# A change to a kernel

A Trainium2 kernel in raw Bass. Each change is traced through the code before it is run; then its result is given, and at the end why.

## The inputs

From the reference program:

~~~python
D_MODEL = 2048
BATCH = 1
SEQ = 256
DEPTH = 1
N_Q_HEADS = 16
N_KV_HEADS = 4
Q_GROUP = N_Q_HEADS // N_KV_HEADS
HEAD_DIM = 128
WINDOW = 128
BLOCK = 128
ATTN_WIDTH = N_Q_HEADS * HEAD_DIM
KV_WIDTH = N_KV_HEADS * HEAD_DIM
SSM_WIDTH = D_MODEL // 2
SSM_GROUP = 16
SSM_GROUPS = SSM_WIDTH // SSM_GROUP
SSM_STATE = 64
DT_MIN = 1e-3
DT_MAX = 1e-1
PEER_HEADS = 8
N_KEYS = 128
N_EXPERTS = N_KEYS * N_KEYS
PEER_QDIM = 256
PEER_HALF = PEER_QDIM // 2
PEER_TOPK = 16
PEER_TOKEN_BLOCK = 128
RMS_EPS = 1e-6
IN_WIDTH = ATTN_WIDTH + 2 * KV_WIDTH + SSM_WIDTH + 2 * D_MODEL
IN_SPLITS = (ATTN_WIDTH, ATTN_WIDTH + KV_WIDTH, ATTN_WIDTH + 2 * KV_WIDTH,
             ATTN_WIDTH + 2 * KV_WIDTH + SSM_WIDTH,
             ATTN_WIDTH + 2 * KV_WIDTH + SSM_WIDTH + D_MODEL)
DEPTH_2 = 2
GRID_W = 64
CTX_LEN = 256
Q_BLOCK = 128
ROPE_THETA = 10000.0
EPS = 1e-6
ALPHA = (2 * DEPTH_2) ** 0.25
BETA = (8 * DEPTH_2) ** -0.25
N_EVEN = (DEPTH_2 + 1) // 2
N_ODD = DEPTH_2 // 2
def setup_inputs(seed=0):
    out = dict(first_inputs(seed))
    for name, value in second_inputs(seed + 1).items():
        if name != "x":
            out[name + "_2"] = value
    return out
def setup_inputs(seed=0):
    import zlib
    import numpy as np
    out = dict(_drawn_inputs(seed))
    spreads = {}
    factors = {'mix_norm_g': 4.524,
     'q_norm_g': 8.0,
     'k_norm_g': 8.0,
     'attn_sink': 5.251,
     'ssm_a_re': 8.0,
     'ssm_b_re': 3.213,
     'ssm_b_im': 3.174,
     'ssm_c_re': 3.206,
     'ssm_c_im': 3.2,
     'ffn_norm_g': 3.051,
     'ctx_2': 8.0,
     'c_ctx_2': 4.546,
     'b_mod_2': 8.0,
     'a_q_norm_2': 8.0,
     'a_w_qb_2': 8.0,
     'a_kv_norm_2': 8.0,
     'a_w_kvb_2': 4.862,
     'c_w_in_2': 3.08,
     'c_q_norm_2': 8.0,
     'c_k_norm_2': 8.0,
     'c_w_out_2': 2.977}
    for name, (base, spread) in spreads.items():
        noise = np.random.default_rng([zlib.crc32(name.encode()), seed]).standard_normal(out[name].shape)
        drawn = base * np.exp(spread * noise) if base else spread * noise
        out[name] = __import__('jax').numpy.asarray(drawn.astype(out[name].dtype))
    for name, factor in factors.items():
        out[name] = (out[name] * factor).astype(out[name].dtype)
    return out
~~~

## The kernel

This version passes the check below. Parts that the changes do not touch are left out, as marked.

~~~python
from contextlib import ExitStack
import concourse.bass as bass
from concourse import mybir
import numpy as np
F32 = mybir.dt.float32
F32R = mybir.dt.float32r
U32 = mybir.dt.uint32
ALU = mybir.AluOpType
ACT = mybir.ActivationFunctionType
AX = mybir.AxisListType.X
P = 128
T = 256
D = 2048
# ... lines 14 to 18 left out
TOPK = 16
PH = 8
SELECT = 8
MLAH = 8
ALPHA = float(4 ** 0.25)
TURN = 6.283185
MAGIC = 12582912.0
NEG = -1e30
LOWEST = -3.4e38
PHASES = [("u", 8), ("v", 4), ("mix", 136), ("gate", 12), ("glu", 16), ("attno", 16),
          ("wout", 16), ("wq", 16),
          ("down0", 64), ("up0", 64), ("down1", 64), ("up1", 64),
          ("lat", 9), ("conv", 32), ("agate", 8), ("mla0", 4), ("mla1", 3), ("aout", 16),
          ("k1", 4), ("v1", 4), ("q1", 16), ("attn1", 16), ("cout", 16)]
D_, M_ = True, False
SLOTS = [(D_, M_, M_), (M_, M_), (D_, M_), (D_, M_), (M_, M_), (D_, M_), (D_, M_), (M_, M_)]
MIXED = {"mix": [t for slot in SLOTS for t in slot]}
MIX = len(MIXED["mix"])
UNITS = 64
G0, N0, A0 = {}, {}, {}
_g = _n = _a = 0
DENSE_AT = []
for _name, _c in PHASES:
    G0[_name], N0[_name], A0[_name] = _g, _n, _a
    _pat = MIXED.get(_name, [True])
    for _t in range(_c):
# ... lines 45 to 51 stand in the diff
VEC, _v = {}, 0
for _name, _c in [("mix_g", 16), ("qg", 1), ("kg", 1), ("sink", 16), ("ffn_g", 16), ("ssm_re", 64),
                  ("ssm_im", 64), ("ssm_ls", 64), ("ssm_d", 8), ("cvec", 32), ("bmod", 96),
                  ("lng", 32), ("lnb", 32), ("convw", 24), ("aqn", 4), ("akvn", 4), ("cqn", 1),
                  ("ckn", 1), ("slope", 16), ("eps", 1), ("halfpi", 1), ("tab", 32)]:
    VEC[_name] = (_v, _c)
    _v += _c
NVEC = (_v + 7) // 8 * 8
CONST = {}
_v = 0
for _name, _c in [("ident", 128), ("ones", 128), ("iota", 128), ("nd", 512), ("rm", 1024),
                  ("rg", 512), ("perm_m", 128), ("perm_g", 128), ("pick", 8)]:
    CONST[_name] = (_v, _c)
    _v += _c
NCONST = _v
def at(c, i, s):
    return c if i is None or s == 0 else i * s + c
class Tile:
    def __init__(self, phase, j, i=None, per=0, dper=None, acc=1, skip=0):
        self.i, self.gs = i, per
        self.ns = per if dper is None else dper
        g0 = G0[phase] + j + skip
        self.slot, self.g0 = g0 % RING, g0
        pat = MIXED.get(phase, [True])
        jd = sum(pat[t % len(pat)] for t in range(j + skip))
        self.n0 = N0[phase] + jd
        self.par = self.n0 % 2
        self.a0 = A0[phase] + (4 * jd if phase.startswith("mla") else jd)
# ... lines 80 to 83 left out
    def bank(self):
        return self.a0 % 4
    def bank_free(self):
        return at(self.a0 // 4 + 1, self.i, self.ns // 4)
    def next(self):
        t = Tile.__new__(Tile)
        t.i, t.gs, t.ns, t.n0 = self.i, self.gs, self.ns, self.n0 + 1
        t.g0 = DENSE_AT[t.n0] if t.n0 < NDENSE else None
        t.slot = t.g0 % RING if t.g0 is not None else None
        t.par = t.n0 % 2
# ... lines 94 to 106 left out
class Loop:
# ... lines 108 to 115 left out
    def __exit__(self, *a):
        if a[0] is None:
# ... lines 118 to 121 left out
def build(nc, stream, vecs, consts, x_in, ctx_in, ssm_b, ssm_c, subkeys, out):
    es = ExitStack()
    with es:
# ... lines 125 to 127 left out
        def place(name, shape, dt, off):
            n = int(np.prod(shape[1:])) * 4
            assert base + off + n <= top, (name, off + n, top - base)
            mem[name] = nc.alloc_sbuf_tensor_at(name, shape, dt, offset=base + off)
            return mem[name]
        K = 1024
# ... lines 134 to 139 left out
        small = place("small", [P, 448], F32, o)
        mods = place("mods", [P, 2, 48, 2], F32, o + 1792)
        Dd = (base + o + 1792 + 768 + 191) // 256 * 256 + 64 - base
        X = place("X", [P, KC, T], F32, Dd)
        h_hi = place("h_hi", [P, KC, T], F32R, Dd + 16 * K)
        h_lo = place("h_lo", [P, KC, T], F32R, Dd + 32 * K)
        qku = place("qku", [P, 28, T], F32, Dd + 48 * K)
        v_tok = place("v_tok", [P, 2, 512], F32, Dd + 76 * K)
        gates = place("gates", [P, 32, T], F32, Dd + 80 * K)
        TA = Dd + 112 * K
        sq = place("sq", [P, 2, 4, T], F32, TA)
        rs = place("rs", [P, 2, T], F32, TA + 8 * K)
        ht = place("ht", [P, KC, T], F32, Dd + 80 * K)
        sq5 = place("sq5", [P, 5, T], F32, TA)
        rq5 = place("rq5", [P, 5, T], F32, TA + 5 * K)
        sco = place("sco", [P, 2, T], F32, TA + 11 * K)
        prt = place("prt", [P, 2, T], F32, TA + 13 * K)
        st = small[:, 16:32]
        cs = small[:, 32:64].rearrange("p (k s) -> p k s", s=2)
        s5_r, s5_fh, s5_fl, s5_kr, s5_ki = (small[:, 64 + 64 * n:128 + 64 * n] for n in range(5))
        s5w = place("s5w", [P, 14, 64], F32, TA + 10 * K)
        b_st = place("b_st", [P, 2, 2, 2, P], F32, Dd + 4 * K)
        c_out = place("c_out", [P, 2, 8, 3, 32], F32, Dd + 8 * K)
        c_st = place("c_st", [P, 2, 8, 32], F32, Dd + 14 * K)
        rot = place("rot", [P, 3, 2, 16, 16], F32, Dd + 80 * K)
        ph = place("ph", [P, 3, 8, 32], F32, Dd + 86 * K)
# ... lines 166 to 173 stand in the diff
        rt = cst[:, _nd:_nd + 512].rearrange("p (a b c) -> p a b c", a=2, b=16)
        ya_hi = place("ya_hi", [P, 8, T], F32R, Dd)
        ya_lo = place("ya_lo", [P, 8, T], F32R, Dd + 8 * K)
        m_lo = place("m_lo", [P, KC, T], F32R, Dd + 48 * K)
        m_hi = place("m_hi", [P, KC, T], F32R, Dd + 96 * K)
        sg = place("sg", [P, 2, 512], F32, Dd + 68 * K)
        HE = P // 2
        ab = place("ab", [P, HE, T], F32, Dd + 48 * K)
        sk = place("sk", [P, 16, P], F32, Dd + 48 * K)
        kt = place("kt", [P, 3, T], F32, TA)
        ix = place("ix", [P, 2, 3, P], F32, TA + 3 * K)
        sv = place("sv", [P, 2, PH, TOPK], F32, TA + 6 * K)
        qs = place("qs", [P, 4, T], F32, TA + 7 * K)
        tv = place("tv", [P, 2, 16, TOPK], F32, TA + 11 * K)
        ti = place("ti", [P, 2, 16, TOPK], F32, TA + 13 * K)
        vv = place("vv", [P, 4, 2, TOPK], F32, TA + 15 * K)
        ii = place("ii", [P, 4, 2, TOPK], U32, TA + 15 * K + 512)
        mt = place("mt", [P, P], F32, TA + 16 * K)
        cand = place("cand", [P, TOPK, TOPK], F32, TA + 7 * K)
        cand2 = place("cand2", [P, TOPK, TOPK], F32, TA + 8 * K)
        eq = place("eq", [P, 2, TOPK, TOPK], F32, TA + 9 * K)
        oh2 = place("oh2", [P, 2, 8, P], F32, TA + 3 * K)
        oh1 = place("oh1", [P, 2, 8, HE], F32, TA + 11 * K)
        wp_hi = place("wp_hi", [P, 2, T], F32R, TA + 3 * K)
        wp_lo = place("wp_lo", [P, 2, T], F32R, TA + 5 * K)
# ... lines 199 to 250 left out
        def C(name, a=0, b=None):
            s, n = CONST[name]
            return cst[:, s + a:s + (n if b is None else b)]
        banks = es.enter_context(nc.psum_tensor("banks", [P, 8, 512], F32))
        def bank(b, n=512, a=0):
            return banks[:, b, a:a + n]
        sems = {}
        def S(name):
            if name not in sems:
                sems[name] = es.enter_context(nc.semaphore(name))
            return sems[name]
        tile_loaded = [S(f"tile_loaded{r}") for r in range(RING)]
        lo_done = [S("lo_done_pool"), S("lo_done_dve")]
        hi_done, mm_done = S("hi_done"), S("mm_done")
        acc_free = [S(f"acc_free{b}") for b in range(4)]
        HALF = BLK // 2
        def hi_split(act, t):
            if t.g0 is None:
                return
            act.wait_ge(tile_loaded[t.slot], t.loaded())
            if t.n0 >= 2:
                act.wait_ge(mm_done, at(DENSE_AT[t.n0 - 2] + 1, t.i, t.gs))
            for h in range(2):
                s = slice(h * HALF, (h + 1) * HALF)
                act.copy(w_hi[:, t.par, s], ring[:, t.slot, s]).then_inc(hi_done, 1)
        def lo_split(eng, t, h):
            if t.g0 is None:
                return
            eng.wait_ge(hi_done, at(2 * t.n0 + 2 - h, t.i, 2 * t.ns))
            s = slice((1 - h) * HALF, (2 - h) * HALF)
            eng.tensor_tensor(w_lo[:, t.par, s], ring[:, t.slot, s], w_hi[:, t.par, s].bitcast(F32),
                              ALU.subtract).then_inc(lo_done[h], 1)
        def wait_weights(pe, t):
# ... lines 284 to 291 stand in the diff
                    before[k]()
                if k == HALF:
                    pe.wait_ge(lo_done[0], at(t.n0 + 1, t.i, t.ns))
                for w, x in ((w_hi, xh), (w_lo, xh), (w_hi, xl)):
                    m = pe.matmul(bank(b, n), w[:, t.par, k], x(k), start=(k == 0 and w is w_hi and x is xh),
                                  stop=(k == BLK - 1 and x is xl))
            m.then_inc(mm_done, 1)
        def xh1(k): return h_hi[:, k]
        def xl1(k): return h_lo[:, k]
        def xm_hi(k): return m_hi[:, k]
        def xm_lo(k): return m_lo[:, k]
        def mix_at(v, n):
            return sum(len(slot) for slot in SLOTS[:v]) + n
        def dense_slot(c0, v):
            return Tile("mix", MIX * c0 + mix_at(v, 0))
        block = es.enter_context(nc.Block())
        @block.sync
        def _(sp):
            for r in range(RING):
                sp.dma_start(ring[:, r], stream[r]).then_inc(tile_loaded[r], 16)
            with sp.Fori(1, NTILES // RING, 1) as i:
                for r in range(RING):
                    sp.wait_ge(mm_done, (i - 1) * RING + (r + 1))
                    sp.dma_start(ring[:, r], stream[i * RING + r]).then_inc(tile_loaded[r], 16)
            for g in range(NTILES // RING * RING, NTILES):
                sp.wait_ge(mm_done, g - RING + 1)
                sp.dma_start(ring[:, g % RING], stream[g]).then_inc(tile_loaded[g % RING], 16)
        @block.scalar
        def _(act):
# ... lines 321 to 342 left out
            def split_hi(src, dst, ready, done, n=4, w=4, b0=0):
                for q in range(n):
                    if ready is not None:
                        act.wait_ge(ready, q + 1 + b0)
                    act.copy(dst[:, w * q:w * q + w], src[:, w * q:w * q + w]).then_inc(done, 1)
            norm_stats(0)
            split_hi(ht, h_hi, S("ht_ready0"), S("h_hi_done0"))
            act.wait_ge(S("ht_ready0"), 4)
            act.dma_start(b_st[:, 0], ssm_b[0]).then_inc(S("b_loaded"), 16)
            act.dma_start(c_st[:], ssm_c[0]).then_inc(S("c_loaded"), 16)
            def tables(c0):
                act.wait_ge(S("phs_ready"), c0 + 1)
                act.activation(tab[c0 % 2][:], ph[:, 0:2], ACT.Sin, scale=TURN).then_inc(S("tab_ready"), 1)
            for j in range(8):
                hi_split(act, Tile("u", j).next())
                if j == 6:
                    tables(0)
            for j in range(4):
                hi_split(act, Tile("v", j).next())
            def mod_out(b):
                act.wait_ge(mm_done, Tile("mix", MIX * (b // 3) + mix_at((1, 4, 7)[b % 3], 1)).done())
                act.copy(mtmp[:], bank(7)).then_inc(S("mod_out"), 1)
            def mod_back(b):
                act.wait_ge(S("mod_turned"), b + 1)
                act.copy(modf[:, 8 * b:8 * b + 8], bank(7, 8)).then_inc(S("mod_read"), 1)
            def mix_out(c0, v):
                t = dense_slot(c0, v)
# ... lines 370 to 379 stand in the diff
            for c0 in range(8):
                if c0 < 7:
                    act.wait_ge(S("bu_done"), 8 * c0 + 1)
                    act.dma_start(b_st[:, 1 - c0 % 2], ssm_b[c0 + 1]).then_inc(S("b_loaded"), 16)
                    act.wait_ge(S("c_made"), c0 + 1)
                    act.dma_start(c_st[:], ssm_c[c0 + 1]).then_inc(S("c_loaded"), 16)
                if c0:
                    mod_back(3 * c0 - 1)
                mix_out(c0, 0)
                hi_split(act, dense_slot(c0, 0).next())
                mod_out(3 * c0)
                mod_back(3 * c0)
                hi_split(act, dense_slot(c0, 2).next())
                if c0:
                    gelu(c0 - 1)
                mix_out(c0, 2)
                mix_out(c0, 3)
                hi_split(act, dense_slot(c0, 3).next())
                if c0 < 7:
                    tables(c0 + 1)
                mod_out(3 * c0 + 1)
                mod_back(3 * c0 + 1)
                hi_split(act, dense_slot(c0, 5).next())
                mix_out(c0, 5)
                mix_out(c0, 6)
                hi_split(act, dense_slot(c0, 6).next())
                mod_out(3 * c0 + 2)
            mod_back(23)
            act.wait_ge(S("rot_ready"), 2 * UNITS)
            act.dma_start(C("nd"), consts[:, _nd:_nd + 512]).then_inc(S("nd_back"), 16)
            gelu(7)
            def squares(g):
                if g:
                    act.wait_ge(S("norm5_done"), g)
                act.activation(sq5[:, 0], qku[:, 16 + g], ACT.Square)
                act.activation(sq5[:, 1:5], qku[:, 4 * g:4 * g + 4], ACT.Square).then_inc(S("sq5_ready"), 1)
# ... lines 416 to 424 left out
            for j in range(12):
                t = Tile("gate", j)
                hi_split(act, t.next())
                if j == 0:
                    act.wait_ge(S("gelu_done"), 8)
                    for q in range(2):
                        act.copy(ya_hi[:, 4 * q:4 * q + 4], qku[:, 20 + 4 * q:24 + 4 * q])\
                            .then_inc(S("ya_hi_done"), 1)
                act.wait_ge(mm_done, t.done())
                act.activation(gates[:, j], bank(t.bank(), T), ACT.Sigmoid).then_inc(acc_free[t.bank()], 1)
# ... lines 435 to 438 left out
            def o_hi(q):
                act.wait_ge(S("o_ready"), 4 * q + 4)
                act.copy(h_hi[:, 4 * q:4 * q + 4], qku[:, 4 * q:4 * q + 4]).then_inc(S("o_hi_done"), 1)
            for h in range(HEADS):
# ... lines 443 to 450 left out
                act.copy(prt[:], bank(6)).then_inc(S("prt_ready"), 1)
                if h % 2:
# ... lines 453 to 457 left out
                    act.activation(sg[:, h // 2 % 2], bank(t.bank()), ACT.Sigmoid).then_inc(S("sg_ready"), 1)
# ... lines 459 to 463 left out
            for j in range(KC):
                hi_split(act, Tile("attno", j).next())
                act.wait_ge(S("merged_ready"), j + 1)
                act.copy(m_hi[:, j], gates[:, j]).then_inc(S("m_hi_done"), 1)
# ... lines 468 to 474 left out
            with act.Fori(0, 4, 1) as i:
                for j in range(4):
# ... lines 477 to 480 left out
                    act.copy(qs[:, j], bank(t.bank(), T)).then_inc(acc_free[t.bank()], 1)
# ... lines 482 to 484 left out
            def up_act(half):
                with act.Fori(0, 16, 1) as i:
                    for j in range(4):
                        hi_split(act, Tile(f"up{half}", j, i, 4).next())
# ... lines 489 to 512 left out
            def mixer_in_hi(n, seqs):
                for q in range(4):
                    act.wait_ge(S("hm_ready"), q + 1 + 4 * n)
                    act.copy(h2_hi[:, 4 * q:4 * q + 4], hm[:, 4 * q:4 * q + 4]).then_inc(S("hm_hi"), 1)
# ... lines 517 to 529 left out
            with act.Fori(0, 8, 1) as i:
# ... lines 531 to 535 left out
                act.copy(cvc[:], bank(tc.bank())).then_inc(S("cvc_ready"), 1)
# ... lines 537 to 546 left out
            for q in range(4):
                act.copy(lh[:, 2 * q:2 * q + 2], lat[:, 2 * q:2 * q + 2]).then_inc(S("lh_done"), 1)
            for hh in range(2):
# ... lines 550 to 562 left out
                for j in range(4):
# ... lines 564 to 576 left out
                    for b in range(2):
                        act.copy(mpt[:, b], bank(b)).then_inc(S("mpt_act"), 1)
            def act_out(name, layer, n):
                act.wait_ge(S("mixed"), 1 + layer)
                src = mx if layer == 0 else q1
                for q in range(4):
                    act.copy(h2_hi[:, 4 * q:4 * q + 4, 0:n], src[:, 4 * q:4 * q + 4]).then_inc(S("mx_hi"), 1)
# ... lines 584 to 649 left out
            for h in range(HEADS):
# ... lines 651 to 658 left out
                act.copy(xt(4, 2), bank(6).rearrange("p (a t) -> p a t", a=2)).then_inc(S("h1pt_act"), 1)
# ... lines 660 to 664 left out
        def _(pool):
# ... lines 666 to 668 left out
            def rotation(u):
# ... lines 670 to 673 left out
                A_ = lambda a: a.unsqueeze(2).to_broadcast([P, 16, 16])
                B_ = lambda a: a.unsqueeze(1).to_broadcast([P, 16, 16])
                if u >= 3:
                    pool.wait_ge(S("pq_ready"), u - 2)
                for f, (p0, p1, p2, p3, op) in enumerate(((ca, cb, sa, sb_, ALU.subtract),
                                                          (sa, cb, ca, sb_, ALU.add))):
# ... lines 680 to 688 left out
            for u in range(UNITS):
# ... lines 690 to 692 left out
                if u + 3 < UNITS:
                    rotation(u + 3)
            for j in range(12):
                lo_split(pool, Tile("gate", j).next(), 0)
# ... lines 697 to 706 left out
            pool.wait_ge(lo_done[1], N0["down0"] + 1)
# ... lines 708 to 714 left out
            def gates_pool(half):
# ... lines 716 to 719 left out
                with pool.Fori(0, 16, 1) as i:
                    for j in range(2):
                        b0 = lambda n: at(2 * 16 * half + j + n, i, 2)
                        ts = bass.ds(i * 16 + 8 * j, 8)
                        gt = kt[:, 2, ts].unsqueeze(2).to_broadcast([P, 8, HE])
# ... lines 725 to 756 left out
        def _(dve):
# ... lines 758 to 771 left out
            L(dve.tensor_scalar(W(8), W(3), MAGIC, MAGIC, ALU.add, ALU.subtract))
            L(dve.tensor_tensor(W(4), W(3), W(8), ALU.subtract))
            L(dve.tensor_scalar(W(9), W(4), 0.25, None, ALU.add))
            L(dve.tensor_scalar(W(8), W(9), MAGIC, MAGIC, ALU.add, ALU.subtract))
            L(dve.tensor_scalar(s5_fh, W(4), MAGIC / 4096, MAGIC / 4096, ALU.add, ALU.subtract))
            L(dve.tensor_tensor(s5_fl, W(4), s5_fh, ALU.subtract))
            dve.tensor_tensor(W(5), W(9), W(8), ALU.subtract).then_inc(S("s5_dve"), 1)
            dve.wait_ge(S("s5_act"), 3)
            L(dve.tensor_tensor(W(8), s5_r, W(7), ALU.mult))
            L(dve.tensor_scalar(W(8), W(8), 1.0, None, ALU.subtract))
# ... lines 782 to 784 left out
            L(dve.tensor_tensor(W(10), W(10), W(11), ALU.add))
# ... lines 786 to 788 left out
            L(dve.tensor_tensor(W(11), W(11), W(12), ALU.add))
# ... lines 790 to 792 left out
            L(dve.tensor_tensor(W(11), W(11), W(12), ALU.subtract))
# ... lines 794 to 801 left out
            def split_lo(src, dst, hi, done_hi, done, n=4, w=4):
                for q in range(n):
                    dve.wait_ge(done_hi, q + 1)
                    s = slice(w * q, w * q + w)
                    dve.tensor_tensor(dst[:, s], src[:, s], hi[:, s].bitcast(F32), ALU.subtract).then_inc(done, 1)
# ... lines 807 to 813 left out
            def cols(a, c0):
                return a[:, 8 * c0:8 * c0 + 8].unsqueeze(2).to_broadcast([P, 8, 32])
            def phases_dve(c0):
                if c0:
                    dve.wait_ge(S("tab_ready"), c0)
                tb = TABV.unsqueeze(1).to_broadcast([P, 8, 32])
                fh, fl = cols(s5_fh, c0), cols(s5_fl, c0)
                L(dve.tensor_tensor(ph[:, 0], fh, tb, ALU.mult))
                L(dve.tensor_scalar(ph[:, 1], ph[:, 0], MAGIC, MAGIC, ALU.add, ALU.subtract))
                L(dve.tensor_tensor(ph[:, 0], ph[:, 0], ph[:, 1], ALU.subtract))
                L(dve.tensor_tensor(ph[:, 1], fl, tb, ALU.mult))
                L(dve.tensor_tensor(ph[:, 0], ph[:, 0], ph[:, 1], ALU.add))
                L(dve.tensor_scalar(ph[:, 1], ph[:, 0], 0.25, None, ALU.add))
                for f in range(2):
                    L(dve.tensor_scalar(ph[:, 2], ph[:, f], MAGIC, MAGIC, ALU.add, ALU.subtract))
                    m = dve.tensor_tensor(ph[:, f], ph[:, f], ph[:, 2], ALU.subtract)
# ... lines 830 to 833 left out
            def coeffs_dve(c0):
# ... lines 835 to 839 left out
                co = c_out[:, c0 % 2]
                L(dve.tensor_tensor(ph[:, 0], c_st[:, 0], kr, ALU.mult))
                L(dve.tensor_tensor(ph[:, 1], c_st[:, 1], ki, ALU.mult))
                L(dve.tensor_tensor(co[:, :, 0], ph[:, 0], ph[:, 1], ALU.subtract))
                L(dve.tensor_tensor(co[:, :, 1], ph[:, 1], ph[:, 0], ALU.subtract))
                L(dve.tensor_tensor(ph[:, 0], c_st[:, 0], ki, ALU.mult))
                L(dve.tensor_tensor(ph[:, 1], c_st[:, 1], kr, ALU.mult))
                L(dve.tensor_tensor(ph[:, 0], ph[:, 0], ph[:, 1], ALU.add))
                dve.tensor_scalar(co[:, :, 2], ph[:, 0], -1.0, None, ALU.mult).then_inc(S("c_made"), 1)
            for j in range(8):
                t = Tile("u", j)
                lo_split(dve, t.next(), 1)
                dve.wait_ge(mm_done, t.done())
                dve.tensor_scalar(qku[:, 20 + j], bank(t.bank(), T), 1.0, None, ALU.mult)\
                    .then_inc(acc_free[t.bank()], 1)
                if j == 4:
                    phases_dve(0)
            for b in range(4):
                dve.wait_ge(acc_free[b], 2)
            dve.sem_inc(S("u_ready"), 1)
            for j in range(4):
                lo_split(dve, Tile("v", j).next(), 1)
                if j == 2:
                    coeffs_dve(0)
            dve.wait_ge(mm_done, Tile("v", 3).done())
            for tt in range(2):
# ... lines 866 to 871 stand in the diff
                r = rot[:, u % 3].rearrange("p f a b -> p f (a b)")
# ... lines 873 to 891 stand in the diff
                dve.wait_ge(S("scanned"), u + 1)
# ... lines 893 to 899 stand in the diff
                dve.wait_ge(S("out_done"), 8 * c0 + 8)
                if c0:
# ... lines 902 to 907 stand in the diff
                c0, v = u // 8, u % 8
                scan(u)
                if v == 1 and c0:
                    y_sum(c0 - 1)
                if u + 1 < UNITS:
                    demod(u + 1)
                remod(u)
                if u + 1 < UNITS:
                    mix_add(u + 1)
                if v in (1, 2, 4, 5, 7):
                    lo_split(dve, dense_slot(c0, (0, 0, 2, 3, 3, 5, 6, 6)[v]).next(), 1)
                if v == 3 and c0 < 7:
                    phases_dve(c0 + 1)
                if v == 6 and c0 < 7:
                    coeffs_dve(c0 + 1)
            y_sum(7)
            def heads_scaled(g):
                dve.wait_ge(S("root5"), g + 1)
                L(dve.reciprocal(rq5[:], rq5[:]))
                dve.scalar_tensor_tensor(qku[:, 16 + g], qku[:, 16 + g], V("kg"), rq5[:, 0], ALU.mult, ALU.mult)
                q = qku[:, 4 * g:4 * g + 4]
                dve.scalar_tensor_tensor(q, q, small[:, 0:1], rq5[:, 1:5], ALU.mult, ALU.mult)\
                    .then_inc(S("qk_ready"), 1)
            for j in range(12):
                lo_split(dve, Tile("gate", j).next(), 1)
                if j == 0:
                    for q in range(2):
                        dve.wait_ge(S("ya_hi_done"), q + 1)
                        dve.tensor_tensor(ya_lo[:, 4 * q:4 * q + 4], qku[:, 20 + 4 * q:24 + 4 * q],
                                          ya_hi[:, 4 * q:4 * q + 4].bitcast(F32), ALU.subtract)\
# ... lines 938 to 940 left out
                if j == 10:
                    dve.wait_ge(S("mod_read"), 24)
                    for layer in range(2):
                        L(dve.tensor_tensor(mods[:, layer], mods[:, layer],
                                            V("bmod", 48 * layer, 48).unsqueeze(2).to_broadcast([P, 48, 2]), ALU.add))
            dve.wait_ge(S("nd_back"), 16)
            def o_read(h):
                dve.wait_ge(S("pv_done"), h + 1)
                dve.tensor_copy(qku[:, h], bank(7, T)).then_inc(S("o_ready"), 1)
            def o_lo(q):
                dve.wait_ge(S("o_hi_done"), q + 1)
                s = slice(4 * q, 4 * q + 4)
                dve.tensor_tensor(h_lo[:, s], qku[:, s], h_hi[:, s].bitcast(F32), ALU.subtract)\
                    .then_inc(S("o_lo_done"), 1)
            for h in range(HEADS):
                t = Tile("glu", h)
                dve.wait_ge(S("scores_done"), h + 1)
                L(dve.scalar_tensor_tensor(sco[:].rearrange("p a t -> p (a t)"), C("nd"), V("slope", h),
                                           bank(4 + h % 2), ALU.mult, ALU.add))
# ... lines 960 to 965 left out
                L(dve.tensor_tensor(st[:, 8:10], st[:, 4:6], st[:, 6:8], ALU.add))
# ... lines 967 to 971 left out
                if h % 2:
# ... lines 973 to 978 left out
                    g = gates[:, 16 + h - 1:16 + h + 1]
# ... lines 980 to 986 left out
            def merged_lo(j):
                dve.wait_ge(S("m_hi_done"), j + 1)
                dve.tensor_tensor(m_lo[:, j], gates[:, j], m_hi[:, j].bitcast(F32), ALU.subtract)\
                    .then_inc(S("m_ready"), 1)
            for j in range(KC):
# ... lines 992 to 996 left out
                dve.tensor_tensor(gates[:, j], gates[:, j], bank(t.bank(), T), ALU.mult)\
                    .then_inc(acc_free[t.bank()], 1)
                dve.wait_ge(acc_free[t.bank()], t.bank_free() + 1)
                dve.tensor_tensor(gates[:, j], gates[:, j], gates[:, 16 + j], ALU.add).then_inc(S("merged_ready"), 1)
# ... lines 1001 to 1004 left out
            with Loop(dve, 4, {}) as i:
                for j in range(4):
# ... lines 1007 to 1010 left out
                    dve.tensor_tensor(x, x, bank(t.bank(), T), ALU.add).then_inc(acc_free[t.bank()], 1)
            dve.wait_ge(mm_done, G0["wq"])
            for b in range(4):
                dve.wait_ge(acc_free[b], 1 + A0["wq"] // 4)
# ... lines 1015 to 1017 left out
            def top16(vals, idx, src, tmp):
                L(dve.max(vals[:, 0:8], src))
                dve.max_index(idx[:, 0:8], vals[:, 0:8], src)
                L(dve.match_replace(tmp, vals[:, 0:8], src, LOWEST))
# ... lines 1022 to 1034 left out
            io16 = C("iota", 0, TOPK).unsqueeze(1).to_broadcast([P, TOPK, TOPK])
            vals, idx = vv[:, 0, 0], ii[:, 0, 0]
            for i in range(PH):
                for tt in range(2):
                    val1, val2, key1, key2 = (a[:, tt, bass.ds(i * 2 + f, 1), :].rearrange("p a k -> p (a k)")
                                      for a in (tv, ti) for f in range(2))
                    rows = lambda a: a.unsqueeze(2).to_broadcast([P, TOPK, TOPK])
                    cols = lambda a: a.unsqueeze(1).to_broadcast([P, TOPK, TOPK])
                    L(dve.tensor_tensor(cand[:], rows(val1), cols(val2), ALU.add))
# ... lines 1044 to 1047 left out
                    for f, kk in ((0, key1), (1, key2)):
                        L(dve.tensor_tensor(eq[:, f], rows(ii[:, 1 + f, 0]), io16, ALU.is_equal))
                        L(dve.tensor_tensor(eq[:, f], eq[:, f], cols(kk), ALU.mult))
                        L(dve.tensor_reduce(vv[:, 1 + f, 0], eq[:, f], AX, ALU.add))
                    L(dve.tensor_scalar(ix[:, tt, 0:2, bass.ds(i * TOPK, TOPK)], vv[:, 1:3, 0], 1.0, None, ALU.mult))
                    L(dve.tensor_scalar(sv[:, tt, i], vals, vals[:, 0:1], None, ALU.subtract))
            dve.sem_inc(S("sel_shifted"), 1)
            dve.wait_ge(S("sel_exp"), 1)
            L(dve.tensor_reduce(mt[:, 0:16], sv[:].rearrange("p a h k -> p (a h) k"), AX, ALU.add))
            L(dve.reciprocal(mt[:, 16:32], mt[:, 0:16]))
            for tt in range(2):
                L(dve.tensor_tensor(ix[:, tt, 2].rearrange("p (h k) -> p h k", k=TOPK), sv[:, tt],
                                    mt[:, 16 + 8 * tt:24 + 8 * tt].unsqueeze(2).to_broadcast([P, PH, TOPK]), ALU.mult))
            dve.sem_inc(S("ix_ready"), 1)
            dve.wait_ge(lo_done[1], N0["down0"] + 4 * SELECT + 1)
# ... lines 1063 to 1073 left out
            def gates_dve(half):
                dve.wait_ge(S("acts_done"), half + 1)
                dve.wait_ge(acc_free[(A0[f"up{half}"] - 1) % 4], (A0[f"up{half}"] - 1) // 4 + 2)
                cnt = lambda b, i, n: at(2 * 16 * half + b + n, i, 4)
                toks = lambda b, i: slice(8 * b, 8 * b + 8) if i is None else bass.ds(i * 32 + 8 * b, 8)
                def onehots(b, i):
                    dve.wait_ge(S("gate_mm"), cnt(b, i, 1))
                    key1 = kt[:, 0, toks(b, i)].unsqueeze(2).to_broadcast([P, 8, HE])
                    io = C("iota", half * HE, half * HE + HE).unsqueeze(1).to_broadcast([P, 8, HE])
                    dve.tensor_tensor(oh1[:, b % 2], key1, io, ALU.is_equal).then_inc(S("oh1_eq"), 1)
                    key2 = kt[:, 1, toks(b, i)].unsqueeze(2).to_broadcast([P, 8, P])
                    io = C("iota").unsqueeze(1).to_broadcast([P, 8, P])
# ... lines 1086 to 1102 left out
            def up_dve(half):
                with Loop(dve, 16, {}) as i:
                    for j in range(4):
                        t = Tile(f"up{half}", j, i, 4)
                        e = lambda n: at(64 * half + j + n, i, 4)
                        dve.wait_ge(mm_done, at(G0[f"up{half}"] + j - 1, i, 4))
# ... lines 1109 to 1111 left out
                        dve.tensor_tensor(wp_lo[:, j % 2], ab[:, i * 4 + j], wp_hi[:, j % 2].bitcast(F32),
                                          ALU.subtract).then_inc(S("wp_ready"), 1)
                        lo_split(dve, t.next(), 1)
                dve.wait_ge(mm_done, G0[f"up{half}"] + 64)
                for b in range(8):
                    x = X[:, 2 * b:2 * b + 2]
                    dve.tensor_tensor(x, x, bank(b).rearrange("p (a t) -> p a t", a=2), ALU.add)\
# ... lines 1119 to 1127 left out
            for layer in range(2):
                L(dve.tensor_scalar(mods[:, layer, 16:32], mods[:, layer, 16:32], 1.0, None, ALU.add))
            dve.wait_ge(S("ctx_loaded"), 16)
            def mixer_in(n, xs):
                for q in range(4):
                    for k in range(4 * q, 4 * q + 4):
                        for s_ in range(2):
                            m = dve.tensor_scalar(hm[:, k, s_ * T:(s_ + 1) * T], xs(k, s_), md(n, 1, k, s_),
                                                  md(n, 0, k, s_), ALU.mult, ALU.add)
                    m.then_inc(S("hm_ready"), 1)
                for q in range(4):
                    s_ = slice(4 * q, 4 * q + 4)
                    dve.wait_ge(S("hm_hi"), q + 1 + 4 * n)
                    dve.tensor_tensor(h2_lo[:, s_], hm[:, s_], h2_hi[:, s_].bitcast(F32), ALU.subtract)\
# ... lines 1142 to 1151 left out
            def rotate(x, swapped, tabs, a, n, scratch):
                L(dve.tensor_tensor(scratch, swapped, C(tabs, a, a + n), ALU.mult))
                L(dve.tensor_tensor(x, x, C(tabs, 0, n), ALU.mult))
                L(dve.tensor_tensor(x, x, scratch, ALU.add))
# ... lines 1156 to 1166 left out
            with Loop(dve, 8, {chain: 6}) as i:
# ... lines 1168 to 1180 left out
                L(dve.scalar_tensor_tensor(a, cvu[:, :, 4:4 + T], w(1), a, ALU.mult, ALU.add))
                L(dve.scalar_tensor_tensor(a, cvu[:, :, 5:5 + T], w(2), a, ALU.mult, ALU.add))
# ... lines 1183 to 1192 left out
            for q in range(4):
                dve.wait_ge(S("lh_done"), q + 1)
                s_ = slice(2 * q, 2 * q + 2)
                dve.tensor_tensor(ll[:, s_], lat[:, s_], lh[:, s_].bitcast(F32), ALU.subtract)\
# ... lines 1197 to 1237 left out
            def dve_out(name, layer, n):
                src = mx if layer == 0 else q1
                for q in range(4):
                    dve.wait_ge(S("mx_hi"), q + 1 + 4 * layer)
                    s_ = slice(4 * q, 4 * q + 4)
                    dve.tensor_tensor(h2_lo[:, s_, 0:n], src[:, s_], h2_hi[:, s_, 0:n].bitcast(F32), ALU.subtract)\
                        .then_inc(S("mx_ready"), 1)
                dve.wait_ge(S("xx_scaled"), 4 + 4 * layer)
                def step(j, i, k):
# ... lines 1247 to 1249 left out
                    for s_ in range(n // T):
                        x = XX[:, k, s_ * T:(s_ + 1) * T]
                        gcol = md(layer, 2, k, s_) if i is None else mdd(layer, 2, k, s_)
                        m = dve.scalar_tensor_tensor(x, bank(t.bank(), T, s_ * T), gcol, x, ALU.mult, ALU.add)
# ... lines 1254 to 1260 left out
                for b in range(4):
                    e = A0[name] + 16 - 4 + b
# ... lines 1263 to 1265 left out
                for q in range(4):
                    x = XX[:, 4 * q:4 * q + 4, 0:n]
                    dve.tensor_tensor(x, x, lnm[:, 0:n].unsqueeze(1).to_broadcast([P, 4, n]), ALU.subtract)\
# ... lines 1269 to 1271 left out
                for q in range(4):
# ... lines 1273 to 1276 left out
                    for k in range(4 * q, 4 * q + 4):
                        x = XX[:, k, 0:n]
                        m = dve.tensor_scalar(x, x, V("lnb", 16 * layer + k), None, ALU.add)
# ... lines 1280 to 1298 left out
            def rope_dve(nrm, swapped, a, b, final):
                L(dve.tensor_tensor(a, swapped, C("rg", T, 2 * T), ALU.mult))
                L(dve.tensor_tensor(b, nrm, C("rg", 0, T), ALU.mult))
                return dve.tensor_tensor(final, a, b, ALU.add)
# ... lines 1303 to 1366 left out
        def _(pe):
# ... lines 1368 to 1376 left out
            with pe.Fori(0, 2, 1) as i:
                for j in range(4):
                    dense(pe, Tile("u", j, i, 4), xh1, xl1)
            def bu(u):
# ... lines 1381 to 1383 left out
                if u >= 2:
                    pe.wait_ge(S("bu_free"), u - 1)
                j, d = v // 2, v % 2
                s_ = slice(32 * j, 32 * j + 32)
                for f in range(2):
                    m = pe.matmul(bank(4 + u % 2, T, f * T), b_st[s_, c0 % 2, d, f], qku[s_, 20 + c0],
                                  start=True, stop=True)
                m.then_inc(S("bu_done"), 1)
            for j in range(4):
                t = Tile("v", j)
                wait_weights(pe, t)
                for tt in range(2):
                    o = Tile("v", tt)
                    if j == 0:
                        pe.wait_ge(acc_free[o.bank()], o.bank_free())
# ... lines 1399 to 1411 left out
                    m = pe.matmul(banks[32 * j:32 * j + 32, 7, :], csp[:, 4 * (q % 4) + j], ring[:, t.slot, 4 * j:4 * j + 4],
                                  start=(q % 4 == 0), stop=(q % 4 == 3))
                m.then_inc(mm_done, 1)
            def mod_turn(b):
                pe.wait_ge(S("mod_out"), b + 1)
                for n in range(4):
                    m = pe.matmul(bank(7, 2, 2 * n), mtmp[:, n * P:(n + 1) * P], C("pick", 0, 2), start=True, stop=True)
                m.then_inc(S("mod_turned"), 1)
            def ssm_out(u):
                c0, v = u // 8, u % 8
                j = v // 2
                pe.wait_ge(S("pq_ready"), u + 1)
                if v == 0 and c0:
                    pe.wait_ge(S("y_ready"), c0)
                for n, (sel, f, z) in enumerate(((0, 0, 0), (2, 0, 1), (2, 1, 0), (1, 1, 1))):
                    m = pe.matmul(banks[32 * j:32 * j + 32, 6, 0:T], c_out[:, c0 % 2, v, sel], pq[:, u % 2, f, z],
                                  start=(v % 2 == 0 and n == 0), stop=(v % 2 == 1 and n == 3))
                m.then_inc(S("out_done"), 1)
            pe.wait_ge(S("csp_ready"), 1)
            q = 0
            for u in range(UNITS):
                c0, v = u // 8, u % 8
                if u + 1 < UNITS:
                    bu(u + 1)
                if v in (0, 2, 5) and q:
                    mod_turn(q // 4 - 1)
# ... lines 1438 to 1454 stand in the diff
                        pe.wait_ge(S("root5"), j // 2)
                    for a in range(2):
                        pe.matmul(bank(4 + a), C("ones"), sq5[:, 1 + 2 * a:3 + 2 * a], start=True, stop=True)
                    pe.matmul(bank(6, T), C("ones"), sq5[:, 0], start=True, stop=True).then_inc(S("norm5_done"), 1)
            def scores(h):
                if h == 0:
                    pe.wait_ge(S("qk_ready"), 4)
                for b in range(2):
                    m = pe.matmul(bank(4 + h % 2, T, b * T), qku[:, h, b * P:(b + 1) * P], qku[:, 16 + h // GROUP],
                                  start=True, stop=True)
                m.then_inc(S("scores_done"), 1)
            def probs_turn(h):
                pe.wait_ge(S("prb_ready"), h + 1)
                for kc in range(2):
                    for b in range(2):
                        m = pe.transpose(bank(6, P, kc * T + b * P), sco[:, b, kc * P:(kc + 1) * P], C("ident"))
                m.then_inc(S("ptr_done"), 1)
            def values(h):
                pe.wait_ge(S("prt_ready"), h + 1)
                if h:
                    pe.wait_ge(S("o_ready"), h)
                for kc in range(2):
                    m = pe.matmul(bank(7, T), v_tok[:, kc, h // GROUP * P:(h // GROUP + 1) * P], prt[:, kc],
                                  start=(kc == 0), stop=(kc == 1))
                m.then_inc(S("pv_done"), 1)
            scores(0)
            pe.wait_ge(S("ya_ready"), 2)
            for h in range(HEADS):
                t = Tile("glu", h)
                wait_weights(pe, t)
                pe.wait_ge(acc_free[t.bank()], t.bank_free())
# ... lines 1486 to 1501 left out
            for j in range(KC):
                dense(pe, Tile("attno", j), xh1, xl1, before={4 * n: o_wait(n + 1) for n in range(4)} if j == 0 else {})
            for j in range(4):
                dense(pe, Tile("wout", j), xm_hi, xm_lo,
                      before={4 * n: m_wait(4 * n + 4) for n in range(4)} if j == 0 else {})
            with pe.Fori(0, 3, 1) as i:
                for j in range(4):
                    dense(pe, Tile("wout", j, i, 4, skip=4), xm_hi, xm_lo)
# ... lines 1510 to 1513 left out
            def sub_scores(j, i):
                pe.wait_ge(acc_free[Tile("wq", j).bank()], at(A0["wq"] // 4 + (A0["wq"] % 4 + j) // 4 + 2, i, 1))
# ... lines 1516 to 1523 left out
            with pe.Fori(0, 4, 1) as i:
                for j in range(4):
                    dense(pe, Tile("wq", j, i, 4), xh1, xl1)
# ... lines 1527 to 1529 left out
            with pe.Fori(0, 16, 1) as i:
                for j in range(4):
                    dense(pe, Tile("down0", j, i, 4), xh1, xl1)
# ... lines 1533 to 1549 left out
            def up_pe(half):
                pe.wait_ge(S("gates_in"), 32 * (half + 1))
                for b in range(4):
                    a = A0[f"up{half}"] + b
                    pe.wait_ge(acc_free[a % 4], a // 4 + 1)
                def tile(j, i, first):
                    t = Tile(f"up{half}", j, i, 4, skip=0 if first else 4)
# ... lines 1557 to 1572 left out
            with pe.Fori(0, 16, 1) as i:
                for j in range(4):
                    dense(pe, Tile("down1", j, i, 4), xh1, xl1)
# ... lines 1576 to 1581 left out
            for j in range(9):
                dense(pe, Tile("lat", j), xh2, xl2, N2)
# ... lines 1584 to 1589 left out
            with pe.Fori(0, 8, 1) as i:
                for j in range(4):
                    dense(pe, Tile("conv", j, i, 4), xh2, xl2, N2)
            with pe.Fori(0, 2, 1) as i:
                for j in range(4):
                    dense(pe, Tile("agate", j, i, 4), xh2, xl2, N2)
# ... lines 1596 to 1660 left out
            def pe_out(name, layer, n):
                pe.wait_ge(S("mx_ready"), 4 + 4 * layer)
                xh, xl = (lambda k: h2_hi[:, k, 0:n]), (lambda k: h2_lo[:, k, 0:n])
                with pe.Fori(0, 4 if layer == 0 else 3, 1) as i:
                    for j in range(4):
                        dense(pe, Tile(name, j, i, 4), xh, xl, n)
                if layer:
                    for j in range(4):
                        dense(pe, Tile(name, 12 + j), xh, xl, n)
# ... lines 1670 to 1680 left out
            for j in range(4):
                dense(pe, Tile("k1", j), xh2, xl2, N2)
            def v1_tile(j):
                t = Tile("v1", j)
                wait_weights(pe, t)
                for tt in range(4):
                    o = Tile("v1", tt)
                    if j == 0:
                        pe.wait_ge(acc_free[o.bank()], o.bank_free())
# ... lines 1690 to 1715 left out
            for h in range(HEADS):
                dense(pe, Tile("q1", h), xh, xl)
# ... lines 1718 to 1729 left out
            dense(pe, Tile("attn1", 0), xh, xl)
# ... lines 1731 to 1733 left out
            for h in range(HEADS):
                if h + 1 < HEADS:
                    dense(pe, Tile("attn1", h + 1), xh, xl)
# ... lines 1737 to 1753 left out
def lay_out(inp):
    f = np.float32
    A = {k: np.asarray(v) for k, v in inp.items()}
# ... lines 1757 to 1771 left out
    parts += [np.stack([next(d) if p else next(q) for p in 8 * MIXED["mix"]]), w[32:44]]
# ... lines 1773 to 1776 left out
    up = A["peer_up"][0].reshape(P, P, D)
    parts += [down[0:64], up[0:64], down[64:], up[64:]]
# ... lines 1779 to 1882 left out
~~~

## The check

Each version is built for the chip and then run in the instruction-level simulator with its race detector on. The run must end, and the outputs must be finite and agree with the reference within bounds. A version can fail by a data race, a semaphore race, a deadlock, NaN or inf, wrong values, a read of memory that it has not written, or a refusal by the build. The simulator fills memory that was never written with NaN and refuses most reads of bytes that still belong to an earlier tile.

## Change 1, to the kernel above

~~~diff
--- before.py
+++ after.py
@@ -45,7 +45,7 @@
         if _pat[_t % len(_pat)]:
             DENSE_AT.append(_g)
             _n += 1
-            if not _name.startswith("up"):
+            if not _name.startswith("up") and _name != "mix":
                 _a += 4 if _name.startswith("mla") else 1
         _g += 1
 NTILES, NDENSE = _g, _n
@@ -166,8 +166,7 @@
         tab0 = place("tab0", [P, 2, 8, 32], F32, Dd + 89 * K)
         us2 = place("us2", [P, T], F32, Dd + 91 * K)
         pq = place("pq", [P, 2, 2, 2, T], F32, TA)
-        td = place("td", [P, 2, 2, T], F32, TA + 8 * K)
-        scn = place("scn", [P, 2, T], F32, TA + 12 * K)
+        td = place("td", [P, 2, T], F32, TA + 8 * K)
         tab1 = place("tab1", [P, 2, 8, 32], F32, TA + 14 * K)
         tab = [tab0, tab1]
         _nd = CONST["nd"][0]
@@ -284,8 +283,9 @@
             for h in range(2):
                 pe.wait_ge(lo_done[h], at(t.n0 + 1, t.i, t.ns))
         def dense(pe, t, xh, xl, n=T, b=None, before={}):
-            b = t.bank() if b is None else b
-            pe.wait_ge(acc_free[b], t.bank_free())
+            if b is None:
+                b = t.bank()
+                pe.wait_ge(acc_free[b], t.bank_free())
             pe.wait_ge(lo_done[1], at(t.n0 + 1, t.i, t.ns))
             for k in range(BLK):
                 if k in before:
@@ -370,10 +370,10 @@
                 d = 5 * c0 + (0, 2, 3, 5, 6).index(v)
                 act.wait_ge(mm_done, t.done())
                 if d < 20:
-                    m = act.copy(qku[:, d], bank(t.bank(), T))
+                    m = act.copy(qku[:, d], bank(d % 2, T))
                 else:
-                    m = act.activation(gates[:, d - 8], bank(t.bank(), T), ACT.Sigmoid)
-                m.then_inc(acc_free[t.bank()], 1)
+                    m = act.activation(gates[:, d - 8], bank(d % 2, T), ACT.Sigmoid)
+                m.then_inc(S("mix_read"), 1)
             def gelu(c0):
                 act.wait_ge(S("y_ready"), c0 + 1)
                 act.activation(qku[:, 20 + c0], us2[:], ACT.Gelu).then_inc(S("gelu_done"), 1)
@@ -866,6 +866,8 @@
                 t = Tile("v", tt)
                 dve.tensor_copy(v_tok[:, tt], bank(t.bank())).then_inc(acc_free[t.bank()], 1)
                 dve.sem_inc(acc_free[Tile("v", 2 + tt).bank()], 1)
+            crossed = bank(2).rearrange("p (z t) -> p z t", z=2)
+            scanned = bank(3).rearrange("p (z t) -> p z t", z=2)
             def turned(u, a):
                 return a[:, :, ::-1] if u % 2 else a
             def demod(u):
@@ -873,19 +875,19 @@
                 dve.wait_ge(S("rot_ready"), 2 * (u + 1))
                 dve.wait_ge(S("bu_done"), u + 1)
                 src = turned(u, bank(4 + u % 2).rearrange("p (f t) -> p f t", f=2))
-                dve.tensor_tensor(td[:, 1], src, r[:, 1:2].to_broadcast([P, 2, T]), ALU.mult)
+                dve.tensor_tensor(td[:], src, r[:, 0:1].to_broadcast([P, 2, T]), ALU.mult)
                 if u:
                     dve.wait_ge(S("scanned"), u)
-                dve.tensor_tensor(td[:, 0], src, r[:, 0:1].to_broadcast([P, 2, T]), ALU.mult).then_inc(S("bu_free"), 1)
+                dve.tensor_tensor(crossed, src, r[:, 1:2].to_broadcast([P, 2, T]), ALU.mult).then_inc(S("bu_free"), 1)
             def mix_add(u):
                 dve.wait_ge(S("bu_free"), u + 1)
-                dve.tensor_tensor(td[:, 0, 0], td[:, 0, 0], td[:, 1, 1], ALU.add)
-                dve.tensor_tensor(td[:, 0, 1], td[:, 0, 1], td[:, 1, 0], ALU.subtract).then_inc(S("td_ready"), 1)
+                dve.tensor_tensor(crossed[:, 1], td[:, 0], crossed[:, 1], ALU.add)
+                dve.tensor_tensor(crossed[:, 0], td[:, 1], crossed[:, 0], ALU.subtract).then_inc(S("td_ready"), 1)
             def scan(u):
                 dve.wait_ge(S("td_ready"), u + 1)
                 dec = s5_r[:, u:u + 1].to_broadcast([P, T])
                 for z in range(2):
-                    m = dve.tensor_tensor_scan(scn[:, z], dec, td[:, 0, z], 0.0, ALU.mult, ALU.add)
+                    m = dve.tensor_tensor_scan(scanned[:, z], dec, crossed[:, 1 - z], 0.0, ALU.mult, ALU.add)
                 m.then_inc(S("scanned"), 1)
             def remod(u):
                 r = rot[:, u % 3].rearrange("p f a b -> p f (a b)")
@@ -893,7 +895,7 @@
                 if u >= 2:
                     dve.wait_ge(S("out_done"), u - 1)
                 for f in range(2):
-                    m = dve.tensor_tensor(turned(u, pq[:, u % 2, f]), scn[:], r[:, f:f + 1].to_broadcast([P, 2, T]),
+                    m = dve.tensor_tensor(turned(u, pq[:, u % 2, f]), scanned, r[:, f:f + 1].to_broadcast([P, 2, T]),
                                           ALU.mult)
                 m.then_inc(S("pq_ready"), 1)
             def y_sum(c0):
@@ -902,6 +904,8 @@
                     dve.wait_ge(S("gelu_done"), c0)
                 dve.scalar_tensor_tensor(us2[:], qku[:, 20 + c0], V("ssm_d", c0), bank(6, T), ALU.mult, ALU.add)\
                     .then_inc(S("y_ready"), 1)
+            for b in (2, 3):
+                dve.wait_ge(acc_free[b], A0["gate"] // 4 + 1)
             demod(0)
             mix_add(0)
             for u in range(UNITS):
@@ -1438,17 +1442,23 @@
                 for n, is_dense in enumerate(SLOTS[v]):
                     t = Tile("mix", MIX * c0 + mix_at(v, n))
                     if is_dense:
-                        dense(pe, t, xh1, xl1)
+                        d = t.n0 - N0["mix"]
+                        if d < 2:
+                            pe.wait_ge(acc_free[d], A0["gate"] // 4 + 1)
+                        else:
+                            pe.wait_ge(S("mix_read"), d - 1)
+                        dense(pe, t, xh1, xl1, b=d % 2)
                     else:
                         mod_tile(t, q)
                         q += 1
                 if u:
                     ssm_out(u - 1)
             mod_turn(23)
+            pe.wait_ge(S("mix_read"), 40)
             for j in range(12):
+                if j == 2:
+                    ssm_out(UNITS - 1)
                 dense(pe, Tile("gate", j), xh1, xl1)
-                if j == 0:
-                    ssm_out(UNITS - 1)
                 if j % 2 == 1 and j < 8:
                     pe.wait_ge(S("sq5_ready"), j // 2 + 1)
                     if j > 1:
~~~

### Trace

1. Hunks in order.
- `_a` no longer advances for "mix"; A0 of every later phase drops by 40.
- `td` becomes [P,2,T], `scn` is removed; SBUF at TA + 8K to 12K.
- `dense` skips the `acc_free` wait when `b` is given.
- `mix_out` reads `bank(d % 2)` and increments `mix_read` instead of `acc_free`.
- `crossed` = bank 2 and `scanned` = bank 3 are named on DVE.
- `demod`, `mix_add` and `scan` move their working data into banks 2 and 3; the z order is swapped.
- `remod` reads `scanned` from PSUM.
- DVE waits `acc_free[2]` and `acc_free[3]` at `A0["gate"] // 4 + 1`.
- PE: mix dense tiles use banks 0 and 1 with `mix_read`; a wait for `mix_read` 40 precedes the gates; `ssm_out(UNITS - 1)` moves from after gate 0 to before gate 2.

2. Counts. A0: u 0, v 8, mix 12, gate now 12 (52 before). The shift of 40 is a multiple of 4, so later banks are unchanged and each later threshold falls by 10. Mix gave each bank 10 increments, now none. The convention is that tile a0 waits for `a0 // 4 + 1`, so a bank reads 4 once v is done, which equals `A0["gate"] // 4 + 1` = 4. v's share on banks 2 and 3 comes from `dve.sem_inc(acc_free[Tile("v", 2 + tt).bank()], 1)`. The counts agree.

3. Do mix tiles overwrite unread banks? d = `t.n0 - N0["mix"]` runs 0 to 39, five per c0. d=0 and d=1 wait for `acc_free[d]` 4, which follows the `v_tok` copies of banks 0 and 1. d=2 waits for `mix_read` 1 (tile 0 read), d=20 waits for 19 (tile 18 read), d=39 waits for 38 (tile 37 read). ACT calls `mix_out` with v = 0, 2, 3, 5, 6, so its d rises in the same order and names the same bank. This holds.

4. Arithmetic. Old: z0 = s0·r0 + s1·r1, z1 = s1·r0 − s0·r1. New: `td` = (s0·r0, s1·r0), `crossed` = (s0·r1, s1·r1). Then `crossed[:, 1]` = td0 + crossed1 = z0 and `crossed[:, 0]` = td1 − crossed0 = z1. `scan` reads `crossed[:, 1 - z]`, so z=0 gets z0. The values match.

5. Operand rules. The Trainium skill's PSUM page says that a VectorE instruction may take at most one tensor input from PSUM, the second being read as zeros. `demod`: `src` in PSUM, `r` in SBUF. `mix_add`: `td` in SBUF, `crossed` in PSUM. Scan: `dec` in SBUF, `crossed` in PSUM. `remod`: `scanned` in PSUM, `r` in SBUF. Each takes one, and the writes are fp32. Legal.

6. Reuse of bank 2 within the loop. The order is scan(u), demod(u+1), remod(u), mix_add(u+1). demod(u+1) waits for `scanned` u+1 before writing `crossed`, so scan(u) has read it. mix_add(u+1) waits for `bu_free` u+2, carried by the `crossed` write, which is issued after the `td` write on the same queue. scan(u+1) writes bank 3 after its wait for `td_ready` u+2, carried by mix_add(u+1)'s last write, which is issued after remod(u). remod(u) waits for its own scan through `dve.wait_ge(S("scanned"), u + 1)`. No other engine touches banks 2 and 3 during mix, and u tiles 6 and 7 were read by DVE itself.

7. Gate 2 and gate 3 write banks 2 and 3. Their `acc_free` threshold, 14 // 4 + 1 = 4, is already met, so it gives no protection. Protection comes from `ssm_out(63)`, placed before gate 2, whose `pe.wait_ge(S("pq_ready"), u + 1)` waits for 64, after remod(63). So the move has a purpose. Gates 0 and 1 use banks 0 and 1, behind `mix_read` 40. The banks are safe.

8. Does the move strand anyone waiting on `ssm_out(63)`? Its increment is `out_done`. The mix loop runs `ssm_out(u - 1)` for u = 1 to 63, that is 63 increments; the 64th comes only from the moved call. The waiter is `y_sum(7)`: `dve.wait_ge(S("out_done"), 8 * c0 + 8)` = 64.
PE now must finish gate 0 and gate 1 before issuing it. Gate 1's `dense` begins with `pe.wait_ge(lo_done[1], at(t.n0 + 1, t.i, t.ns))`. n0 of gate 1 = 8 + 4 + 40 + 1 = 53, so it needs 54.

9. Who supplies `lo_done[1]` 54? DVE calls `lo_split(dve, ..., 1)` one tile ahead. The split of u 0 must lie in left-out lines (the first `dense` needs it): 1. The u loop adds 8, through v 0: 9. The v loop adds 4, through mix 0: 13. The unit loop adds five per c0, at v in (1, 2, 4, 5, 7): 40, total 53. The last of these, u = 63 (v = 7), is `dense_slot(7, 6).next()`, which is gate 0. So gate 0 can run with 53.
The 54th is `lo_split(dve, Tile("gate", j).next(), 1)` at j = 0 of the gate loop. In the DVE program it stands after `y_sum(7)`; between the two is only the definition of `heads_scaled`. Pool's gate splits are `lo_split(pool, ..., 0)` and feed `lo_done[0]`, so they cannot help.

10. Following it: DVE finishes remod(63) (`pq_ready` 64) and stops in `y_sum(7)` at `out_done` 64 with the value 63. PE finishes gate 0 and stops in gate 1 at `lo_done[1]` 54 with the value 53. The call that would give `out_done` 64 is next after gate 1 on PE; the split that would give `lo_done[1]` 54 is next after `y_sum(7)` on DVE. Each engine's wait holds its own stream, so neither moves. In the earlier order `ssm_out(63)` followed gate 0, which needs only 53. ACT then also waits, in `gelu(7)` for `y_ready` 8.

11. Could `out_done` reach 64 otherwise? The only printed increment is `m.then_inc(S("out_done"), 1)` in `ssm_out`. Nothing earlier fails on the printed lines: steps 3 to 7 closed.

12. Weighing. The bank moves and arithmetic look sound. The cycle between PE at gate 1 and DVE at `y_sum(7)` is met on every schedule, since both waits are fixed in program order. The forecast is a deadlock near the start of the gate phase.

Verdict before the run: it deadlocks (chance of passing: 3 in 100).

### Result

The version deadlocked.

~~~text
DeadlockException: Deadlock detected!
simulate(): machine quiescent with 55 timeline(s) still parked — deadlock:
  core 0 I-12309: parked on SemWait { wait: SyncWait { sync_type: semaphore, id: 105, ant_name: Some("lo_done_dve"), wait_mode: sem_ge_imm, wait_value: Some(54), wait_reg: None }, receive_overhead_ns: 29 }
  core 0 I-1
~~~

## Trying a fix

Step 10 found this: `lo_done_dve` 54 is gate 1's wait for `lo_done[1]`, which DVE cannot supply before `out_done` 64. The rest of the message is cut. `ssm_out(UNITS - 1)` must precede gate 1, and so still precedes gate 2.

~~~diff
--- before.py
+++ after.py
@@ -1457,5 +1457,5 @@
             pe.wait_ge(S("mix_read"), 40)
             for j in range(12):
-                if j == 2:
+                if j == 1:
                     ssm_out(UNITS - 1)
                 dense(pe, Tile("gate", j), xh1, xl1)
~~~

Gate 0 needs only 53, then `ssm_out(63)` gives `out_done` 64, `y_sum(7)` ends, and DVE supplies 54 for gate 1. The wait for `pq_ready` 64 still stands before gate 2 and gate 3 write banks 2 and 3. No count or space changes. Everything after gate 0 is newly reached, so a left-out line that rests on the old `A0` could still fail; the shift by 40 makes that unlikely. Chance of passing: 91 in 100.

The patched version passed the check.

The run confirms that with `ssm_out(UNITS - 1)` before gate 1 the deadlock is gone, the end is reached and the outputs agree; the patched version was not run on a chip. The patch cures the fault and restores the PE order from before the change. It gives up the call's place after gate 1, while the bank moves and `mix_read` stay.

## Why change 1 failed

The rule comes from the code: each engine's stream stops at its wait, so a call cannot stand behind a wait whose supplier first waits, directly or through another engine, for that call. The kernel before the change made the call right after gate 0. A chip would hang too, since no other printed line increments `out_done`, and the Trainium skill's page "Debugging Trainium Hangs" names an unsatisfiable set of semaphore waits as a usual cause of hangs; not run on one.

The trace in hindsight. Steps 8 to 10 decided it, and the message shows their 54. Recounting gives the same: splits 1 + 8 + 4 + 40 = 53, gate 1 at n0 53, A0 of the gates 12 and threshold 4. Step 10 is false where it calls `ssm_out(63)` next after gate 1 on PE: at j = 1 the wait `pe.wait_ge(S("sq5_ready"), j // 2 + 1)` and the norm matmuls stand between them, and ACT's `squares` comes after `gelu(7)`, which waits for `y_sum(7)`, so that wait would close a second cycle. Step 9 takes the split of u 0 from left-out lines; the parked wait for 54 fits it. Step 8 is false where it says that gate 1's `dense` begins with the wait for `lo_done[1]`: the wait for `acc_free[1]` at 13 // 4 + 1 = 4 comes first, but it is already met. Step 1's range of TA + 8K to 12K is that of the old `td`; the new one ends at TA + 10K, which has no part in the failure. The patched version, which still has the PSUM moves, passed, so the simulator accepts steps 4 to 6. Step 7's reason for the move, bank 2 reuse by gate 2, is met by the old order as well, since a call after gate 0 already precedes gate 2; so step 7's conclusion that the move has a purpose is false.

To carry over. When a call that increments a semaphore is moved later past other waits on its engine, check whether those waits are fed by an engine that first waits, directly or through another engine, for that very increment; here one tile of split-ahead allowed gate 0 but not gate 1.
